# A change to a kernel

A Trainium2 kernel in Tile. Each change is traced through the code before it is run; then its result is given, and at the end why.

## The inputs

From the reference program:

~~~python
D_MODEL = 2048
BATCH = 1
SEQ = 256
DEPTH = 1
CTX_LEN = 256
GRID_W = 64
HG_HEADS = 8
HG_KEY_DIM = 128
HG_VAL_DIM = 128
HG_KEY_WIDTH = HG_HEADS * HG_KEY_DIM
HG_WIDTH = HG_HEADS * HG_VAL_DIM
CONV_CH = D_MODEL - HG_WIDTH
CONV_GROUPS = 8
CONV_WIDTH = 31
CHUNK = 64
D_FF = 5632
FFN_CONV = 3
N_MOD = 6
EPS = 1e-6
LN_EPS = 1e-5
IN_SIZES = (HG_KEY_WIDTH, HG_KEY_WIDTH, HG_KEY_WIDTH, HG_WIDTH, HG_WIDTH, CONV_CH, CONV_CH)
IN_COLS = sum(IN_SIZES)
kernel_name = "hgrn2_conformer_hybrid_dit"
_drawn_inputs = setup_inputs
def setup_inputs(seed: int = 0) -> dict:
    key = jax.random.key(seed)
    ks = jax.random.split(key, 20)
    nrm = lambda k, shape, s: jax.random.normal(k, shape, jnp.float32) * s
    D = D_MODEL
    return {
        "x": nrm(ks[0], (BATCH, SEQ, D), 1.0),
        "c": nrm(ks[1], (BATCH, D), 1.0),
        "ctx": nrm(ks[2], (BATCH, CTX_LEN, D), 1.0),
        "c_ctx": nrm(ks[3], (D,), 1.0),
        "w_mod": nrm(ks[4], (DEPTH, D, N_MOD * D), 0.5 * D ** -0.5),
        "b_mod": nrm(ks[5], (DEPTH, N_MOD * D), 0.02),
        "norm_w": 1.0 + nrm(ks[6], (DEPTH, 4, D), 0.02),
        "w_in": nrm(ks[7], (DEPTH, D, IN_COLS), D ** -0.5),
        "lb_logits": nrm(ks[8], (2, DEPTH, HG_KEY_WIDTH), 1.0),
        "hg_norm_w": 1.0 + nrm(ks[9], (DEPTH, HG_VAL_DIM), 0.02),
        "conv_w": nrm(ks[10], (DEPTH, CONV_WIDTH, CONV_CH), CONV_WIDTH ** -0.5),
        "conv_b": nrm(ks[11], (DEPTH, CONV_CH), 0.02),
        "conv_ln_w": 1.0 + nrm(ks[12], (DEPTH, CONV_CH), 0.02),
        "conv_ln_b": nrm(ks[13], (DEPTH, CONV_CH), 0.02),
        "w_out": nrm(ks[14], (DEPTH, D, D), D ** -0.5),
        "ffn_up": nrm(ks[15], (DEPTH, D, 2 * D_FF), D ** -0.5),
        "ffn_conv_w": nrm(ks[16], (DEPTH, FFN_CONV, FFN_CONV, D_FF), (FFN_CONV * FFN_CONV) ** -0.5),
        "ffn_conv_b": nrm(ks[17], (DEPTH, D_FF), 0.02),
        "ffn_down": nrm(ks[18], (DEPTH, D_FF, D), D_FF ** -0.5),
    }
def setup_inputs(seed=0):
    import zlib
    import numpy as np
    out = dict(_drawn_inputs(seed))
    spreads = {}
    factors = {'ctx': 8.0,
     'c_ctx': 8.0,
     'norm_w': 4.092,
     'hg_norm_w': 22.574,
     'conv_b': 35.286,
     'conv_ln_w': 64.0,
     'conv_ln_b': 64.0,
     'ffn_conv_b': 8.0}
    for name, (base, spread) in spreads.items():
        noise = np.random.default_rng([zlib.crc32(name.encode()), seed]).standard_normal(out[name].shape)
        drawn = base * np.exp(spread * noise) if base else spread * noise
        out[name] = __import__('jax').numpy.asarray(drawn.astype(out[name].dtype))
    for name, factor in factors.items():
        out[name] = (out[name] * factor).astype(out[name].dtype)
    return out
~~~

## The kernel

This version passes the check below. Parts that the changes do not touch are left out, as marked.

~~~python
import numpy as np
import concourse.bacc as bacc
import concourse.bass as bass
import concourse.tile as tile
from concourse import mybir
from concourse.bass_utils import run_bass_kernel_spmd
F32 = mybir.dt.float32
F32R = mybir.dt.float32r
U8 = mybir.dt.uint8
ALU = mybir.AluOpType
AF = mybir.ActivationFunctionType
PSUM = bass.MemoryType.PSUM
P = 128
D = 2048
SEQ = 256
DEPTH = 1
HEADS = 8
HW = 1024
CONVW = 31
DFF = 5632
NFF = DFF // P
KB = D // P
EPS = 1e-6
LN_EPS = 1e-5
TAP = 0.65
ET = mybir.EngineType
P0_ROW = 1
P0_PRIO = 300
P0_X, P0_C = 0, 0
P0_E = 1, 1, 2
GEMV_N = 1
GEMV_CAP = 3
ACT_M = 64
GEMV_H = {"ff": 2, "fb": 0, "q": 1, "b": 1, "a": 0}
GEMV_G = 0.2
GEMV_W = 0.7
WARM2 = 22
G_HEADS = 6
H2_J = 2
P0_ENG = {ET.PE, ET.SP}
Y_DG, Y_CR, Y_CX, Y_O, Y_OT, Y_CT = 18, 7, 6, 2.5, 7, 9
Y_GT, Y_NORM = {2: 14, 3: 14, 4: 5, 5: 5}, 4
WBUF = 2048 + 64
WIDE, NARROW = (0, 0), (16, 16)
LEVELS = (1, 2, 4, 8, 16, 32, 64)
_PCOLS = [
    ("cT", KB),
    ("ccT", KB),
    ("lb", 2 * DEPTH * HEADS),
    ("bmod", 6 * KB),
    ("nw", 4 * KB),
    ("cw", HEADS * CONVW),
    ("cb", HEADS),
    ("lnw", HEADS),
    ("lnb", HEADS),
    ("hgw", 1),
    ("fcw", NFF * 9),
    ("fcb", NFF),
]
_POFF = {}
_n = 0
for _name, _w in _PCOLS:
    _POFF[_name] = (_n, _n + _w)
    _n += _w
NPAR = _n
def _ap(t, off, dims):
    return bass.AP(t.tensor, t.offset + off, [list(t.ap[0])] + [list(d) for d in dims])
class _H2:
    def __init__(self, k, wo, x1):
        self.k, self.nc, self.wo, self.x1 = k, k.nc, wo, x1
        self.ps, self.ht = {}, {}
    def transpose(self, tb, q, dg, bank):
        ps = self.ps[tb, q] = bank("x2T")
        for j in range(4):
            kb = q * 4 + j
            self.nc.tensor.matmul(ps[:, j * P:(j + 1) * P], self.x1[:, tb, kb * P:(kb + 1) * P], dg, start=True,
                                  stop=True)
    def modulate(self, tb, q, act, js=range(4)):
        ps = self.ps[tb, q]
        if 0 in js:
            self.ht[tb, q] = self.wo.tile([P, 4, P], F32, tag="ht2", name="ht2", bufs=3)
        ht = self.ht[tb, q]
        for j in js:
            kb = q * 4 + j
            pv = ps[:, j * P:(j + 1) * P]
            sc, sh = self.k.mc[:, 2, kb:kb + 1], self.k.mc[:, 1, kb:kb + 1]
            if act:
                self.nc.scalar.activation(ht[:, j, :], pv, AF.Identity, scale=sc, bias=sh)
            else:
                self.nc.vector.tensor_scalar(ht[:, j, :], pv, sc, sh, op0=ALU.mult, op1=ALU.add)
    def part(self, i, tb, q):
        return self.k.h2[:, q * 4:(q + 1) * 4, i, tb * P:(tb + 1) * P]
    def hi(self, tb, q):
        self.nc.scalar.copy(self.part(0, tb, q), self.ht[tb, q])
    def lo(self, tb, q):
        self.nc.vector.tensor_sub(self.part(1, tb, q), self.ht.pop((tb, q)), self.part(0, tb, q).bitcast(F32))
class _Kernel:
    def __init__(self, tc, a):
        self.tc = tc
        self.nc = tc.nc
        self.a = a
        self.tasks = {}
        self.due = 0
        self.ms = None
    def raw_tile(self, src, prio=600):
        with self.tc.high_priority(prio):
            raw = self.stg.tile([P, 2048], F32, tag="raw", name="raw", bufs=3)
            self.nc.sync.dma_start(raw, src)
        return raw
    def wtile(self, i, prio=600, hi=None, lo=None):
        src, (oh, ol) = self.srcs[i], self.places[i]
        raw = self.raws.pop(0) if self.raws else self.raw_tile(src, prio)
        with self.tc.high_priority(prio):
            if hi is None:
                hi = self.stg.tile([P, WBUF], F32R, tag="whi", name="whi", bufs=3)[:, oh:oh + 2048]
            self.nc.scalar.copy(hi, raw)
            if lo is None:
                lo = self.stg.tile([P, WBUF], F32R, tag="wlo", name="wlo", bufs=3)[:, ol:ol + 2048]
            self.nc.vector.tensor_sub(lo, raw, hi.bitcast(F32))
        return hi, lo
    def start_stream(self, srcs, places):
        self.srcs = srcs
        self.places = places
        self.raws = []
        self.room = []
        self.pos = 0
        self.nxt = None
        self.prio = 600
    def take(self, ahead=True):
        cur = self.nxt if self.nxt is not None else self.wtile(self.pos)
        self.pos += 1
        self.nxt = None
        if ahead:
            self.stage()
        return cur
    def stage(self):
        room = self.room.pop(0) if self.room else (None, None)
        if self.pos < len(self.srcs):
            self.nxt = self.wtile(self.pos, self.prio, *room)
    def spawn(self, kind, gen):
        old = self.tasks.pop(kind, None)
        if old is not None:
            for _ in old[1]:
                pass
        self.tasks[kind] = [next(gen), gen]
    def tick(self, us):
        for kind in list(self.tasks):
            t = self.tasks[kind]
            t[0] -= us
            while t[0] <= 0:
                w = next(t[1], None)
                if w is None:
                    del self.tasks[kind]
                    break
                t[0] += w
    def finish(self, *kinds):
        for kind in kinds:
            if kind in self.tasks:
                for _ in self.tasks.pop(kind)[1]:
                    pass
    def mm3_w(self, out, hi, lo, xh, xl, kb, start, stop):
        nc = self.nc
        wh = hi[:, kb * P:(kb + 1) * P]
        wl = lo[:, kb * P:(kb + 1) * P]
        nc.tensor.matmul(out, wh, xh, start=start, stop=False)
        nc.tensor.matmul(out, wh, xl, start=False, stop=False)
        nc.tensor.matmul(out, wl, xh, start=False, stop=stop)
    def mm3_x(self, out, hi, lo, xh, xl, kb, start, stop, w=512, tick=True):
        nc = self.nc
        wh = hi[:, kb * w:(kb + 1) * w]
        wl = lo[:, kb * w:(kb + 1) * w]
        nc.tensor.matmul(out, xh, wh, start=start, stop=False)
        nc.tensor.matmul(out, xh, wl, start=False, stop=False)
        nc.tensor.matmul(out, xl, wh, start=False, stop=stop)
        if tick:
            self.tick(w * 3 / 2400)
    def keep_warm(self, n, out, w, x):
        for _ in range(n):
            self.nc.tensor.matmul(out, w, x, start=True, stop=True)
    def mm_tile(self, name="mm"):
        return self.pmm.tile([P, 512], F32, tag="mm", name=name)
    def ax_tile(self, name="ax"):
        return self.pax.tile([P, 512], F32, tag="ax", name=name)
    def par(self, name, i=0, n=1):
        o = _POFF[name][0]
        return self.params[:, o + i:o + i + n]
    def rsqrt(self, out, t):
        self.nc.gpsimd.tensor_tensor(out, t, self.mhalf[:, :out.shape[-1]], op=ALU.pow)
    def order(self, engines=None):
        if self.ms is not None:
            self.ms.__exit__(None, None, None)
        self.ms = None
        if engines:
            self.ms = self.tc.manual_schedule(engines=engines)
            self.ms.__enter__()
    def run(self):
        tc, nc, a = self.tc, self.nc, self.a
        def enter(**kw):
            p = tc.tile_pool(**kw)
            return p, p.__enter__()
        def leave(p):
            p.__exit__(None, None, None)
# ... lines 203 to 208 left out
        self.gemv_list = [(s, kb) for s in (2, 3, 4) for kb in range(KB)]
        win = lambda i, h: a["win"][i, h]
        srcs = []
        for h in range(HEADS):
# ... lines 213 to 221 left out
        self.x0 = self.gp.tile([P, 4, 512], F32, tag="x0", name="x0")
        self.big0 = self.gp.tile([P, 4, 512], F32, name="big0")
        self.big = self.gp.tile([P, 2, 4, 512], F32, tag="big", name="big")
        flat = lambda i: (self.big[:, i - 1] if i else self.big0).rearrange("p b c -> p (b c)")
        self.oT = flat(1).rearrange("p (h t) -> p h t", h=HEADS)
        self.yc = flat(2).rearrange("p (h t) -> p h t", h=HEADS)
        self.new_gacc = lambda: flat(0)
        hTp, self.hTp = enter(name="hTp", bufs=1, side="right")
        self.hT = self.hTp.tile([P, KB, 2, 512], F32R, name="hT")
# ... lines 231 to 253 left out
        self.y_hi = yt.tile([P, KB, SEQ], F32R, name="y_hi")
        y_lo = yt.tile([P, KB - HEADS, SEQ], F32R, name="y_lo")
        y_lo2 = self.gp.tile([P, HEADS, SEQ], F32R, tag="x0", name="y_lo2")
        self.y_lo = [(y_lo2[:, kb, :] if kb < HEADS else y_lo[:, kb - HEADS, :]) for kb in range(KB)]
        for kb in list(range(HEADS, KB)) + list(range(G_HEADS)):
# ... lines 259 to 265 left out
        h2p, h2 = enter(name="h2p", bufs=1, side="right")
        self.h2 = h2.tile([P, KB, 2, SEQ], F32R, name="h2")
        wop, wo = enter(name="wo", bufs=1)
        self.phase2(wo)
        leave(wop)
        leave(ytp)
# ... lines 272 to 274 left out
        self.hid_hi = hid.tile([P, NFF, SEQ], F32R, name="hid_hi")
        self.hid_lo = hid.tile([P, NFF, SEQ], F32R, name="hid_lo")
# ... lines 277 to 289 left out
    def consts(self):
        nc, a, cst = self.nc, self.a, self.cst
        self.params = cst.tile([P, NPAR], F32, name="params")
        nc.sync.dma_start(self.params, a["params"])
        self.ident = cst.tile([P, P], F32, name="ident")
        self.masks = cst.tile([P, 5, 32], U8, name="masks")
        self.onecol = cst.tile([P, 1], F32, name="onecol")
        nc.gpsimd.memset(self.onecol, 1.0)
        self.mhalf = cst.tile([P, 2], F32, name="mhalf")
# ... lines 299 to 301 left out
        mx = cst.tile([P, n], F32, name="lbmx")
# ... lines 303 to 305 left out
        ex = cst.tile([P, DEPTH, n], F32, name="lbex")
# ... lines 307 to 309 left out
        sm = cst.tile([P, n], F32, name="lbsm")
# ... lines 311 to 317 left out
        cum = cst.tile([P, n], F32, name="lbcum")
# ... lines 319 to 321 left out
        self.lb = cst.tile([P, n], F32, name="lbv")
        nc.vector.tensor_sub(self.lb, cum, ex[:, 0, :])
        self.oml = cst.tile([P, n], F32, name="oml")
        nc.vector.tensor_scalar(self.oml, self.lb, -1.0, 1.0, op0=ALU.mult, op1=ALU.add)
        o = _POFF["cT"][0]
        cc = self.params[:, o:o + 2 * KB]
        self.cs = cst.tile([P, 2 * KB], F32, name="cs")
        nc.scalar.activation(self.cs, cc, AF.Sigmoid)
        nc.vector.tensor_mul(self.cs, cc, self.cs)
        self.bsc1 = cst.tile([P, KB], F32, name="bsc1")
        nc.vector.tensor_scalar_add(self.bsc1, self.par("bmod", KB, KB), 1.0)
        self.ab = cst.tile([P, 2, KB, 2], F32, name="ab")
        self.mc = cst.tile([P, 4, KB], F32, name="mc")
    def late_consts(self):
        self.nc.sync.dma_start(self.ident, self.a["ident"])
    def load_masks(self, p0):
        nc, a = self.nc, self.a
        nm = 5 * 32
        mk = p0.tile([P, nm], F32, tag="mk", name="mk")
        nc.sync.dma_start(mk, a["masks"])
        nc.vector.tensor_copy(self.masks.rearrange("p l s -> p (l s)"), mk)
    def phase0(self, p0, px, srcs):
        nc, a = self.nc, self.a
        x0, big = self.x0, self.big
        rstd = p0.tile([P, 4], F32, name="rstd0")
        def load_x(b):
            src = a["x"] if b < 2 else a["ctx"]
            rows = src[0, (b % 2) * P:(b % 2 + 1) * P, :]
            nc.sync.dma_start(x0[:, b, :], rows[:, 0:512])
            nc.sync.dma_start(self.big0[:, b, :], rows[:, 512:1024])
            nc.sync.dma_start(big[:, :, b, :], rows[:, 1024:].rearrange("p (n c) -> p n c", n=2))
        sums = {}
        def square_x(b, i):
            if i == 0:
                sums[b] = self.sm.tile([P, 5], F32, tag="ss5", name="ss5", bufs=4)
            ss = sums[b][:, i:i + 1]
            src = (x0[:, b, :], self.big0[:, b, :], big[:, :, b, :])[i]
            if i == 0 and b:
                junk = p0.tile([P, 512], mybir.dt.bfloat16, tag="mkv", name="junkv")
                nc.vector.scalar_tensor_tensor(junk, src, 1.0 / D, src, op0=ALU.mult, op1=ALU.mult, accum_out=ss)
            else:
                junk = p0.tile([P, 2, 512], mybir.dt.bfloat16, tag="mk", name="junk")
                nc.scalar.activation(junk if i == 2 else junk[:, 0, :], src, AF.Square, scale=D ** -0.5, accum_out=ss)
        def factor_x(b):
            ss = sums[b]
            nc.vector.tensor_scalar(ss[:, 3:4], ss[:, 0:1], ss[:, 1:2], EPS, op0=ALU.add, op1=ALU.add)
            nc.vector.tensor_add(ss[:, 4:5], ss[:, 3:4], ss[:, 2:3])
            self.rsqrt(rstd[:, b:b + 1], ss[:, 4:5])
        def scale_x(b, i):
            x = (x0[:, b, :], self.big0[:, b, :], big[:, :, b, :])[i]
            nc.vector.tensor_scalar_mul(x, x, rstd[:, b:b + 1])
        self.nt = 0
        vps = [self.mm_tile("v") for _ in range(4)]
        vw = self.vx.tile([P, 2, 2, 1024], F32R, tag="vx", name="vw")
        rows = {}
        vt = p0.tile([P, 4, 256], F32, name="vt")
        cz = p0.tile([P, KB, 32], F32, name="cz")
# ... lines 379 to 381 left out
        def gemv_row(q, t):
            if t == 0:
                rows[q] = px.tile([P, 512], F32, tag="row", name="row", bufs=P0_ROW)
            tag, n = (("raw", 3), ("whi", 3), ("wlo", 3))[self.nt % 3]
            self.nt += 1
            w = self.stg.tile([P, 2048 if tag == "raw" else WBUF], F32, tag=tag, name="mraw", bufs=n)[:, 0:2048]
# ... lines 388 to 391 left out
            if t == 3:
                r = p0.tile([P, 512], F32, tag="rows", name="rows")
# ... lines 394 to 396 left out
        def columns(q):
# ... lines 398 to 400 left out
            cv = self.sm.tile([P, 2, 2, 2], F32, tag="cv", name="cv", bufs=2)
            nc.vector.reduce_sum(cv, col.rearrange("p (s j g c) -> p s j c g", s=2, j=2, g=4)[:, :, :, 0:2, :],
                                 axis=mybir.AxisListType.X)
            A = self.ab[:, 1, q * 2:(q + 1) * 2, :]
            B = self.ab[:, 0, q * 2:(q + 1) * 2, :]
# ... lines 406 to 412 left out
        def transpose_x(q):
            for kb in (2 * q, 2 * q + 1):
                tps[kb] = self.ax_tile("xT")
                n, o = divmod(kb * P, 512)
                for b in range(4):
                    src = (x0, self.big0, big[:, 0], big[:, 1])[n][:, b, o:o + P]
                    nc.tensor.transpose(tps[kb][:, b * P:(b + 1) * P], src, self.ident)
        def make_h(q):
            for kb in (2 * q, 2 * q + 1):
                tp = tps.pop(kb)
                ht = p0.tile([P, 512], F32, tag="ht", name="ht", bufs=2)
                for i in range(2):
                    sl = slice(i * 256, (i + 1) * 256)
                    nc.scalar.activation(ht[:, sl], tp[:, sl], AF.Identity, scale=self.ab[:, 1, kb, i:i + 1],
                                         bias=self.ab[:, 0, kb, i:i + 1])
                self.split(self.hT_hi[:, kb, :], self.hT_lo[:, kb, :], ht)
        def v_raw(n, q):
            raw = p0.tile([P, 1024], F32, tag="vraw", name="vraw", bufs=2)
            nc.sync.dma_start(raw, a["wv"][n, q // 2][:, (q % 2) * 1024:(q % 2 + 1) * 1024])
            return raw
        def v_load(n, q):
            self.split(vw[:, n, 0, :], vw[:, n, 1, :], v_raw(n, q))
        def v_part(n, q, ps, b, start, stop):
            for k2 in range(2):
                kb = 2 * q + k2
                self.mm3_x(ps, vw[:, n, 0, :], vw[:, n, 1, :], self.hT_hi[:, kb, b * P:(b + 1) * P],
                           self.hT_lo[:, kb, b * P:(b + 1) * P], k2, start and k2 == 0, stop and k2 == 1)
        def v0(q, b):
            v_part(0, q, vps[b], b, q == 0, q == 7)
        def v1(q, b):
            ps = self.ax_tile("v1")
            v_part(1, q, ps, b, True, True)
            if q:
                v1_add(q, b, ps)
            return ps
        def v1_add(q, b, ps):
            acc = x0[:, b, :]
            if q > 1:
                nc.vector.tensor_add(acc, ps, acc)
                return
            for old, new, sl in ((acc[:, 0:256], acc[:, 0:256], slice(0, 256)),
                                 (vt[:, b, :], vt[:, b, :] if q == 0 else acc[:, 256:512], slice(256, 512))):
                if q == 0:
                    nc.vector.tensor_copy(new, ps[:, sl])
                else:
                    nc.vector.tensor_add(new, ps[:, sl], old)
        def first_x(b):
            tp = self.ax_tile("xT")
            for kb in range(2):
                nc.tensor.transpose(tp[:, kb * P:(kb + 1) * P], x0[:, b, kb * P:(kb + 1) * P], self.ident)
            return tp
        def first_m(b, tp):
            ht = p0.tile([P, 2, P], F32, tag="ht", name="ht", bufs=2)
            for kb in range(2):
                nc.scalar.activation(ht[:, kb, :], tp[:, kb * P:(kb + 1) * P], AF.Identity,
                                     scale=self.ab[:, 1, kb, b // 2:b // 2 + 1], bias=self.ab[:, 0, kb, b // 2:b // 2 + 1])
            return ht
        def first_s(b, ht):
            self.split(self.hT_hi[:, 0:2, b * P:(b + 1) * P], self.hT_lo[:, 0:2, b * P:(b + 1) * P], ht)
        load_x(0)
# ... lines 473 to 496 left out
        def ready_x(b):
            factor_x(b)
            scale_x(b, 0)
        def squares_x(b):
            for i in range(3):
                square_x(b, i)
        ps = v1(0, 0)
# ... lines 504 to 507 left out
        ht = first_m(1, tp)
# ... lines 509 to 513 left out
        ps = v1(0, 1)
        ht = first_m(2, tp)
# ... lines 516 to 521 left out
        ps = v1(0, 2)
# ... lines 523 to 525 left out
        ps = v1(0, 3)
# ... lines 527 to 540 left out
        def step(q, b):
            with self.tc.high_priority(P0_PRIO):
                if b == P0_X:
                    transpose_x(q - 1)
                if b == P0_C:
                    columns(q - 1)
                    make_h(q - 1)
# ... lines 548 to 584 left out
        self.v = self.vx.tile([P, 4, HW], F32, tag="vx", name="v")
# ... lines 586 to 589 left out
    def gemv(self, n):
        self.due = min(self.due + n, len(self.gemv_list))
        for _ in range(min(GEMV_CAP, max(1, round(n)))):
            if self.due < 1 or "cols" in self.tasks:
                break
            self.due -= 1
            self.gemv_tile(*self.gemv_list.pop(0))
    def gemv_tile(self, s, kb):
        nc = self.nc
        w = self.stg.tile([P, 2048], F32, tag="raw", name="graw", bufs=3)
# ... lines 600 to 631 left out
    def gate_rows(self, G, s):
        nc = self.nc
        for q in range(4):
            ps = self.ax_tile("gbc")
            for j in range(4):
                kb = q * 4 + j
                nc.tensor.transpose(ps[:, j * P:(j + 1) * P], self.mc[:, s - 2, kb:kb + 1].to_broadcast([P, P]),
                                    self.ident)
            nc.scalar.copy(G[:, q * 512:(q + 1) * 512], ps)
    def gemm_w(self, key, x, n, late=False):
        hi, lo = self.take()
        ps = self.mm_tile(key)
        wk = lambda w, kb: w[:, kb * P:(kb + 1) * P]
        if late:
            for q in range(KB // 4):
                for i, (w, part) in enumerate(((hi, 0), (lo, 0), (hi, 1))):
                    for kb in range(4 * q, 4 * q + 4):
                        self.nc.tensor.matmul(ps[:, :n], wk(w, kb), x[:, kb, part], start=kb == 0 and i == 0,
                                              stop=kb == KB - 1 and i == 2)
            return ps
        for kb in range(KB):
            self.mm3_w(ps[:, :n], hi, lo, x[:, kb, 0, :n], x[:, kb, 1, :n], kb, kb == 0, kb == KB - 1)
            self.tick(n * 3 / 2400)
        return ps
    def head_gemm(self, h):
        st = {}
        for key, n in (("ff", 512), ("fb", 512), ("q", SEQ)):
            st[key] = self.gemm_w(key, self.hT, n)
            self.gemv(GEMV_H[key] + (1 if h == 0 else 0))
        self.spawn("head", self.head(h, st))
    def head(self, h, st):
        nc, hp = self.nc, self.hp
        FF = self.x0[:, 0:2, :]
        att = self.x0[:, 2:4, :].rearrange("p a (b t) -> p (a b) t", t=SEQ)
        KQ = hp.tile([P, 6, SEQ], F32, tag="KQ", name="KQ")
        K, Q, KC = (KQ[:, 4], KQ[:, 1]), (KQ[:, 3], KQ[:, 2]), (KQ[:, 5], KQ[:, 0])
        for d, key in ((1, "ff"), (0, "fb")):
            i = (0 if d == 1 else 1) * HEADS + h
            nc.scalar.activation(FF[:, d, :], st[key], AF.Sigmoid)
            nc.scalar.activation(FF[:, d, :], FF[:, d, :], AF.Identity, scale=self.oml[:, i:i + 1],
                                 bias=self.lb[:, i:i + 1])
            nc.scalar.activation(_ap(KQ, 4 * SEQ if d else SEQ, [[SEQ if d else -SEQ, 2], [1, SEQ]]),
                                 FF[:, d, :].rearrange("p (a t) -> p a t", a=2), AF.Identity, scale=-1.0,
                                 bias=self.onecol)
        qs = hp.tile([P, SEQ], F32, tag="qs", name="qs")
        nc.scalar.activation(qs, st["q"][:, :SEQ], AF.Sigmoid)
        nc.vector.tensor_mul(qs, st["q"][:, :SEQ], qs)
        ks = hp.tile([P, SEQ], F32, tag="ks", name="ks")
        nc.vector.tensor_add(ks, K[0], K[1])
        nc.vector.tensor_mul(_ap(KQ, 3 * SEQ, [[-SEQ, 2], [1, SEQ]]), FF[:, :, 0:SEQ],
                             qs.unsqueeze(1).to_broadcast([P, 2, SEQ]))
        F = FF.rearrange("p a t -> p (a t)")
        toff, tds, tnext = 0, 512, 0
        kq = [(ks, qs)]
        for m in LEVELS:
            nb = SEQ // m
            if m < 32:
                km = hp.tile([P, SEQ], F32, tag="km", name="km", bufs=5)
                qm = hp.tile([P, SEQ], F32, tag="qm", name="qm", bufs=5)
# ... lines 691 to 705 left out
            else:
                t = lambda d, i: F[:, toff + d * tds + i:toff + d * tds + i + 1]
                for i, o in enumerate(range(0, SEQ, 2 * m)):
                    e0, e1 = slice(o, o + m), slice(o + m, o + 2 * m)
                    for x, e, f in ((Q[0], e0, t(0, 2 * i + 1)), (Q[1], e1, t(1, 2 * i)),
                                    (K[0], e0, t(1, 2 * i + 1)), (K[1], e1, t(0, 2 * i))):
                        nc.scalar.activation(x[:, e], x[:, e], AF.Copy, scale=f)
            nc.vector.tensor_mul(_ap(F, tnext, [[nb // 2, 2], [1, nb // 2]]),
                                 _ap(F, toff, [[tds, 2], [2, nb // 2]]),
                                 _ap(F, toff + 1, [[tds, 2], [2, nb // 2]]))
            toff, tds, tnext = tnext, nb // 2, (512 if m == 1 else tnext + nb)
        te = hp.tile([P, 2], F32, tag="te", name="te")
        nc.vector.tensor_copy(te, _ap(F, toff + 1, [[tds - 1, 2]]))
        n = SEQ - 1
        for d, o, i in ((1, 512 + 512 - 1, -1), (0, SEQ, 1)):
            e = _ap(FF, o, [[i, n]])
            nc.vector.tensor_tensor_scan(e, e, e, 1.0, op0=ALU.mult, op1=ALU.bypass)
        for kc, e in ((KC[0][:, 0:n], FF[:, 1, SEQ + 1:2 * SEQ]), (KC[1][:, 1:SEQ], FF[:, 0, SEQ:SEQ + n])):
            nc.vector.tensor_mul(kc, kc, e)
        yield Y_DG
        def keys(ps, col, k, w, q):
            for b in range(2):
                for j in range(4):
                    i = 4 * b + j
                    nc.tensor.matmul(ps[32 * j:32 * (j + 1), col + b * w:col + (b + 1) * w], k(32 * i), q(32 * i),
                                     start=True, stop=True)
        def level(ps, col, li):
            k, q = kq[li]
            keys(ps, col, lambda o: k[:, o:o + 32], 32,
                 lambda o: q[:, (o ^ 32 if li == 6 else o):(o ^ 32 if li == 6 else o) + 32])
        def part(ps, col):
            return ps[:, col:col + 64].rearrange("p (b t) -> p b t", b=2)
        def choose(li, src):
            nc.vector.copy_predicated(diag, self.masks[:, li, :].unsqueeze(1).to_broadcast([P, 2, 32]), src)
# ... lines 740 to 742 left out
        diag = hp.tile([P, 2, 32], F32, tag="diag", name="diag")
        nc.scalar.copy(diag, part(psd, 0))
        for li in range(4):
            choose(li, part(psd, 64 * (li + 1)))
        yield Y_CR
        psc = self.ax_tile("cr")
        for li in (5, 6):
            level(psc, 384 + 64 * (li - 5), li)
        k, q = kq[7]
        keys(psc, 256, lambda o: k[:, o:o + 32], 64, lambda o: q[:, (o & 128) | (~o & 64):((o & 128) | (~o & 64)) + 64])
        keys(psc, 0, lambda o: K[o // P][:, o:o + 32], P, lambda o: Q[1][:, P:SEQ] if o < P else Q[0][:, 0:P])
        choose(4, part(psc, 384))
        for j in range(4):
            r = slice(32 * j, 32 * (j + 1))
            nc.scalar.copy(_ap(att[r], 32 * (j ^ 1), [[SEQ + P, 2], [1, 32]]), part(psc, 448)[r])
        for p, c in ((0, 64), (64, 0)):
            nc.scalar.copy(_ap(att[p:p + 64], c, [[SEQ + P, 2], [1, 64]]),
                           psc[p:p + 64, 256:384].rearrange("p (b t) -> p b t", b=2))
        nc.scalar.copy(_ap(att, P, [[P, 2], [1, P]]), psc[:, 0:SEQ].rearrange("p (b t) -> p b t", b=2))
        for j in range(4):
            r = slice(32 * j, 32 * (j + 1))
            nc.scalar.copy(_ap(att[r], 32 * j, [[SEQ + P, 2], [1, 32]]), diag[r])
        nc.scalar.activation(Q[0][:, 0:P], Q[0][:, 0:P], AF.Copy, scale=te[:, 0:1])
        nc.scalar.activation(Q[1][:, P:SEQ], Q[1][:, P:SEQ], AF.Copy, scale=te[:, 1:2])
        yield Y_CX
        ps = self.ax_tile("cx")
        for sb in range(2):
# ... lines 770 to 772 left out
        nc.scalar.copy(att[:, 2:4, :], ps.rearrange("p (b t) -> p b t", b=2))
        yield Y_O
        ps = self.ax_tile("o")
        for tb in range(2):
# ... lines 777 to 780 left out
    def readout(self, h, ps):
        nc, hp = self.nc, self.hp
        on = hp.tile([P, SEQ], F32, tag="on", name="on")
        ss = self.sm.tile([P, 2], F32, tag="ss", name="ss", bufs=4)
        rs = self.sm.tile([P, 2], F32, tag="rr", name="rr", bufs=4)
        for tb in range(2):
            nc.scalar.activation(on[:, tb * P:(tb + 1) * P], ps[:, tb * P:(tb + 1) * P], AF.Square,
                                 scale=P ** -0.5, accum_out=ss[:, tb:tb + 1])
        nc.vector.tensor_scalar_add(ss, ss, EPS)
        self.rsqrt(rs, ss)
        for tb in range(2):
            nc.scalar.activation(on[:, tb * P:(tb + 1) * P], ps[:, tb * P:(tb + 1) * P], AF.Copy,
                                 scale=rs[:, tb:tb + 1])
        yield Y_OT
        pt = self.ax_tile("oT")
        for tb in range(2):
            nc.tensor.transpose(pt[:, tb * P:(tb + 1) * P], on[:, tb * P:(tb + 1) * P], self.ident)
        nc.scalar.activation(self.oT[:, h, :], pt[:, 0:SEQ], AF.Copy, scale=self.par("hgw"))
    def conv_gemm(self, j):
        st = {}
        for key in ("b", "a"):
            st[key] = self.gemm_w(key, self.hT, SEQ)
            self.gemv(GEMV_H[key])
        self.spawn("conv", self.conv(j, st))
    def conv(self, j, st):
        nc, hp = self.nc, self.hp
        u = hp.tile([P, SEQ], F32, tag="u", name="u", bufs=2)
        nc.scalar.activation(u, st["b"][:, :SEQ], AF.Sigmoid)
        nc.vector.tensor_mul(u, st["a"][:, :SEQ], u)
        acc = [hp.tile([P, SEQ], F32, tag="acc", name="acc", bufs=2) for _ in range(2)]
        c0 = CONVW // 2
        nc.scalar.activation(acc[0], u, AF.Identity, scale=self.par("cw", j * CONVW + c0), bias=self.par("cb", j))
        nc.gpsimd.memset(acc[1], 0.0)
        for i, k in enumerate([k for k in range(CONVW) if k != c0]):
            o = k - c0
            lo, hi = max(0, -o), min(SEQ, SEQ - o)
            d = acc[i & 1][:, lo:hi]
            nc.vector.scalar_tensor_tensor(d, u[:, lo + o:hi + o], self.par("cw", j * CONVW + k), d,
                                           op0=ALU.mult, op1=ALU.add)
            yield TAP
        nc.vector.tensor_add(acc[0], acc[0], acc[1])
        acc = acc[0]
        self.spawn("norm", self.conv_norm(j, acc))
    def conv_norm(self, j, acc):
        nc, hp = self.nc, self.hp
        yield Y_NORM
        ps = self.ax_tile("ct")
        un = hp.tile([P, SEQ], F32, tag="un", name="un", bufs=1)
        st6 = self.sm.tile([P, 2, 6], F32, tag="st6", name="st6", bufs=2)
        mv = self.sm.tile([P, 2, 2], F32, tag="mv", name="mv", bufs=2)
        for tb in range(2):
            sl = slice(tb * P, (tb + 1) * P)
            nc.tensor.transpose(ps[:, sl], acc[:, sl], self.ident)
        for tb in range(2):
            sl = slice(tb * P, (tb + 1) * P)
            nc.vector.bn_stats(st6[:, tb, :], ps[:, sl])
            nc.vector.bn_aggr(mv[:, tb, :], st6[:, tb, :])
        rs = self.sm.tile([P, 2], F32, tag="rr", name="rr", bufs=4)
        nm = self.sm.tile([P, 2], F32, tag="nm", name="nm", bufs=2)
        nc.vector.tensor_scalar_add(mv[:, :, 1], mv[:, :, 1], LN_EPS)
        self.rsqrt(rs, mv[:, :, 1])
        for tb in range(2):
            sl = slice(tb * P, (tb + 1) * P)
            nc.vector.scalar_tensor_tensor(nm[:, tb:tb + 1], mv[:, tb, 0:1], -1.0, rs[:, tb:tb + 1],
                                           op0=ALU.mult, op1=ALU.mult)
            nc.scalar.activation(un[:, sl], ps[:, sl], AF.Identity, scale=rs[:, tb:tb + 1], bias=nm[:, tb:tb + 1])
        yield Y_CT
        pt = self.ax_tile("cT")
        for tb in range(2):
            sl = slice(tb * P, (tb + 1) * P)
            nc.tensor.transpose(pt[:, sl], un[:, sl], self.ident)
        w, b = self.par("lnw", j), self.par("lnb", j)
        if j == HEADS - 1:
            nc.scalar.activation(self.yc[:, j, :], pt[:, 0:SEQ], AF.Silu, scale=w, bias=b)
        else:
            z = hp.tile([P, SEQ], F32, tag="un", name="z", bufs=1)
            nc.scalar.activation(z, pt[:, 0:SEQ], AF.Identity, scale=w, bias=b)
            nc.scalar.activation(self.yc[:, j, :], z, AF.Sigmoid)
            nc.vector.tensor_mul(self.yc[:, j, :], z, self.yc[:, j, :])
    def split(self, hi, lo, src):
        self.nc.scalar.copy(hi, src)
        self.nc.vector.tensor_sub(lo, src, hi.bitcast(F32))
    def g_gemm(self, h):
        nc = self.nc
        ps = self.gemm_w("g", self.hT, SEQ)
        sg = self.hp.tile([P, SEQ], F32, tag="km", name="sg", bufs=5) if h < G_HEADS else self.yc[:, h, :]
        nc.scalar.activation(sg, ps[:, :SEQ], AF.Silu)
        nc.vector.tensor_mul(self.oT[:, h, :], sg, self.oT[:, h, :])
    def phase2(self, wo):
        nc, a = self.nc, self.a
        x1 = self.vx.tile([P, 2, D], F32, tag="vx", name="x1")
        for tb in range(2):
            nc.sync.dma_start(x1[:, tb, :], a["x"][0, tb * P:(tb + 1) * P, :])
        Y = wo.tile([P, 2, D], F32, name="Y")
        G = wo.tile([P, D], F32, name="G")
        ss = wo.tile([P, 2, 4], F32, name="ss2")
        junk = wo.tile([P, 512], mybir.dt.bfloat16, name="junk2", bufs=1)
        self.gate_rows(G, 2)
        def mm(ps, n, i, kq, ops, tb):
            for k4 in range(4):
                kb = kq * 4 + k4
                self.mm3_x(ps, *ops, self.y_hi[:, kb, tb * P:(tb + 1) * P], self.y_lo[kb][:, tb * P:(tb + 1) * P],
                           k4, i == 0 and k4 == 0, i == 3 and k4 == 3)
        def post(ps, n, tb):
            sl = slice(n * 512, (n + 1) * 512)
            nc.scalar.activation(junk, ps, AF.Square, scale=D ** -0.5, accum_out=ss[:, tb, n:n + 1])
            nc.vector.tensor_mul(Y[:, tb, sl], ps, G[:, sl])
        order = (2, 3, 0, 1)
        for n in range(3):
            ps = [self.mm_tile("wo") for _ in range(2)]
            for i, kq in enumerate(order):
                if n == 2 and i == 3:
                    self.room = [tuple(self.h2[:, k:k + 4].rearrange("p k i t -> p (k i t)") for k in (h, h + 4))
                                 for h in (0, 8)]
                    wroom = self.gp.tile([P, 2, 2048], F32R, tag="big", name="wroom")
                    self.room += [(None, None), (wroom[:, 0], wroom[:, 1])]
                ops = self.take()
                for tb in range(2):
                    mm(ps[tb], n, i, kq, ops, tb)
                self.gemv(GEMV_W)
            for tb in range(2):
                post(ps[tb], n, tb)
        part = wo.tile([P, 2], F32, name="part2")
        nc.vector.reduce_sum(part, ss[:, :, 0:3], axis=mybir.AxisListType.X)
        nc.vector.tensor_scalar_add(part, part, EPS)
        self.x1d = self.tc.dram_tile([2, P, D], F32, name="x1d")
        ps = [self.mm_tile("wo") for _ in range(2)]
        ops = []
        for i, kq in enumerate(order):
            ops.append(self.take())
            mm(ps[0], 3, i, kq, ops[i], 0)
            if i == 0:
                while self.gemv_list:
                    self.finish("cols")
                    self.gemv(1)
        self.order({ET.PE, ET.Activation, ET.DVE})
        self.raws += [self.raw_tile(self.srcs[self.pos + i]) for i in (1, 2)]
        h2 = _H2(self, wo, x1)
        chain = self.residual(wo, x1, Y, G, ps[0], ss, part, junk, 0)
        next(chain)
        next(chain)
        next(chain)
        self.finish("cols")
        for i in range(3):
            mm(ps[1], 3, i, order[i], ops[i], 1)
        dg = next(chain)
        h2.transpose(0, 0, dg, self.ax_tile)
        h2.transpose(0, 1, dg, self.ax_tile)
        mm(ps[1], 3, 3, order[3], ops[3], 1)
        h2.transpose(0, 2, dg, self.ax_tile)
        h2.transpose(0, 3, dg, self.ax_tile)
        h2.modulate(0, 0, 0)
        h2.modulate(0, 1, 1)
        h2.hi(0, 1)
        h2.hi(0, 0)
        chain = self.residual(wo, x1, Y, G, ps[1], ss, part, junk, 1)
        next(chain)
        h2.modulate(0, 2, 1)
        next(chain)
        h2.hi(0, 2)
        next(chain)
        h2.lo(0, 0)
        h2.modulate(0, 3, 1)
        h2.hi(0, 3)
        self.keep_warm(WARM2, self.mm_tile("warm"), self.y_hi[:, 0, 0:P], ops[3][0][:, 0:512])
        dg = next(chain)
        h2.lo(0, 1)
        h2.lo(0, 2)
        for q in range(4):
            h2.transpose(1, q, dg, self.mm_tile)
        h2.modulate(1, 0, 0)
        h2.modulate(1, 1, 1, range(0, H2_J))
        h2.hi(1, 0)
        h2.modulate(1, 1, 1, range(H2_J, 4))
        h2.lo(0, 3)
        h2.lo(1, 0)
        h2.hi(1, 1)
        h2.modulate(1, 2, 0)
        h2.lo(1, 1)
        h2.modulate(1, 3, 1)
        h2.hi(1, 2)
        h2.lo(1, 2)
        h2.hi(1, 3)
        h2.lo(1, 3)
        self.order({ET.PE})
    def residual(self, wo, x1, Y, G, ps, ss, part, junk, tb):
        nc = self.nc
        tile1 = lambda name, n=1, bufs=4: wo.tile([P, n], F32, tag=name, name=name, bufs=bufs)
        nc.scalar.activation(junk, ps, AF.Square, scale=D ** -0.5, accum_out=ss[:, tb, 3:4])
        st, rs = tile1("st2"), tile1("rs2")
        nc.vector.tensor_add(st, ss[:, tb, 3:4], part[:, tb:tb + 1])
        self.rsqrt(rs, st)
        nc.vector.tensor_mul(Y[:, tb, 1536:2048], ps, G[:, 1536:2048])
        yield
        s3 = tile1("s3", 4, 2)
        for n in range(4):
            sl = slice(n * 512, (n + 1) * 512)
            nc.vector.scalar_tensor_tensor(x1[:, tb, sl], Y[:, tb, sl], rs, x1[:, tb, sl], op0=ALU.mult, op1=ALU.add)
            nc.scalar.activation(junk, x1[:, tb, sl], AF.Square, scale=D ** -0.5, accum_out=s3[:, n:n + 1])
        nc.sync.dma_start(self.x1d[tb], x1[:, tb, :])
        yield
        st, rs, t = tile1("st2"), tile1("rs2"), tile1("st3", 2)
        nc.vector.tensor_scalar(t[:, 0:1], s3[:, 0:1], s3[:, 1:2], s3[:, 2:3], op0=ALU.add, op1=ALU.add)
        nc.vector.tensor_scalar(st, s3[:, 3:4], t[:, 0:1], EPS, op0=ALU.add, op1=ALU.add)
        self.rsqrt(rs, st)
        yield
        dg = wo.tile([P, P], F32, tag="dg2", name="dg2", bufs=2)
        nc.vector.tensor_scalar_mul(dg, self.ident, rs)
        yield dg
    def phase3(self, up):
        nc = self.nc
        for j in range(NFF):
            ps = self.gemm_w("gate", self.h2, SEQ, j == 0)
            ge = self.gate_conv(up, j, ps)
            if j == 0:
                self.settle()
            self.prio = 600 if j else 0
            ps = self.gemm_w("val", self.h2, SEQ)
            self.prio = 600
            hd = up.tile([P, SEQ], F32, tag="hd", name="hd")
            nc.vector.tensor_mul(hd, ps[:, :SEQ], ge)
            self.split(self.hid_hi[:, j, :], self.hid_lo[:, j, :], hd)
    def settle(self):
        ps = self.ax_tile("warm")
        for i in range(4):
            self.nc.tensor.transpose(ps[:, i * P:(i + 1) * P], self.ident, self.ident)
        self.keep_warm(3, ps, self.h2[:, 0, 0, 0:P], self.h2[:, 0].rearrange("p i t -> p (i t)"))
    def gate_conv(self, up, j, ps):
        nc = self.nc
        g = up.tile([P, 4, 64], F32, tag="gate", name="gate")
        acc = up.tile([P, 4, 64], F32, tag="gacc3", name="gacc3")
        psv = ps[:, :SEQ].rearrange("p (r c) -> p r c", r=4)
        nc.scalar.copy(g, psv)
        nc.scalar.activation(acc, psv, AF.Identity, scale=self.par("fcw", j * 9 + 4), bias=self.par("fcb", j))
        taps = [(dy, dx) for dy in (-1, 0, 1) for dx in (-1, 0, 1) if dy or dx]
        for dy, dx in taps:
            r0, r1 = max(0, -dy), min(4, 4 - dy)
            c0, c1 = max(0, -dx), min(64, 64 - dx)
            o = acc[:, r0:r1, c0:c1]
            nc.vector.scalar_tensor_tensor(o, g[:, r0 + dy:r1 + dy, c0 + dx:c1 + dx],
                                           self.par("fcw", j * 9 + (dy + 1) * 3 + dx + 1), o,
                                           op0=ALU.mult, op1=ALU.add)
        ge = up.tile([P, SEQ], F32, tag="ge", name="ge")
        nc.scalar.activation(ge, acc.rearrange("p r c -> p (r c)"), AF.Gelu)
        return ge
    def phase4(self, dn):
        nc, a = self.nc, self.a
        x1 = dn.tile([P, 2, D], F32, name="x1r")
        Y = dn.tile([P, 2, D], F32, name="Y4")
        ss = dn.tile([P, 2, 4], F32, name="ss4")
        self.new_gacc = lambda: dn.tile([P, D], F32, tag="gacc", name="gacc4")
        self.gemv_list = [(5, kb) for kb in range(KB)]
        NQ = NFF // 4
        G, late = None, []
        def mm(kq, ops, tb):
            for k4 in range(4):
                kb = kq * 4 + k4
                self.mm3_x(ps[tb], *ops, self.hid_hi[:, kb, tb * P:(tb + 1) * P],
                           self.hid_lo[:, kb, tb * P:(tb + 1) * P], k4, kb == 0, kb == NFF - 1)
        for n in range(4):
            ps = [self.mm_tile("dn") for _ in range(2)]
            for kq in range(NQ):
                if n == 3 and kq == NQ - 2:
# ... lines 1044 to 1052 left out
                if not self.gemv_list and not self.tasks and G is None:
                    G = dn.tile([P, D], F32, tag="gacc", name="G4")
                    self.gate_rows(G, 5)
                    for tb in range(2):
                        nc.sync.dma_start(x1[:, tb, :], self.x1d[tb])
                        for w in late:
                            nc.vector.tensor_mul(Y[:, tb, w], Y[:, tb, w], G[:, w])
            if n == 3:
                rs = dn.tile([P, 2], F32, name="rs4")
                st = dn.tile([P, 2], F32, name="st4")
                part = dn.tile([P, 2], F32, name="part4")
                nc.vector.reduce_sum(part, ss[:, :, 0:3], axis=mybir.AxisListType.X)
                nc.vector.tensor_scalar_add(part, part, EPS)
            sl = slice(n * 512, (n + 1) * 512)
            for tb in range(2):
                junk = dn.tile([P, 512], F32, tag="junk", name="junk4")
                nc.scalar.activation(junk, ps[tb], AF.Square, scale=D ** -0.5, accum_out=ss[:, tb, n:n + 1])
                if n == 3:
                    nc.vector.tensor_add(st[:, tb:tb + 1], part[:, tb:tb + 1], ss[:, tb, 3:4])
                    self.rsqrt(rs[:, tb:tb + 1], st[:, tb:tb + 1])
                if G is None:
                    nc.vector.tensor_copy(Y[:, tb, sl], ps[tb])
# ... lines 1075 to 1078 left out
        for tb in range(2):
            for n in range(4):
                sl = slice(n * 512, (n + 1) * 512)
                nc.vector.scalar_tensor_tensor(Y[:, tb, sl], Y[:, tb, sl], rs[:, tb:tb + 1], x1[:, tb, sl],
                                               op0=ALU.mult, op1=ALU.add)
                nc.sync.dma_start(a["out"][0, tb * P:(tb + 1) * P, sl], Y[:, tb, sl])
def _col_tiles(w):
    c = w.shape[1] // P
    return np.ascontiguousarray(w.reshape(KB, P, c, P).transpose(2, 1, 0, 3)).reshape(c, P, KB * P)
def _row_tiles(w):
    k, c = w.shape
    t = w.reshape(k // 512, 4, P, c // 512, 512).transpose(3, 0, 2, 1, 4)
    return np.ascontiguousarray(t).reshape(c // 512, k // 512, P, 2048)
def _cols(v):
    v = v.reshape(v.shape[:-1] + (v.shape[-1] // P, P))
    return np.moveaxis(v, -1, 0).reshape(P, -1)
def _pack(inputs):
    w_mod, w_in = inputs["w_mod"][0], inputs["w_in"][0]
# ... lines 1097 to 1101 left out
    a["wm2"] = np.stack([np.ascontiguousarray(w_mod[:, s * D:(s + 1) * D]).reshape(KB, P, D) for s in range(2, 6)])
    sl = lambda i: w_in[:, i * HW:(i + 1) * HW]
    a["wv"] = _row_tiles(sl(3))
    a["win"] = np.stack([_col_tiles(sl(i)) for i in (1, 2, 0, 4, 5, 6)])
# ... lines 1106 to 1122 left out
    }
    a["params"] = np.ascontiguousarray(np.concatenate([parts[n] for n, _ in _PCOLS], axis=1))
    i = np.arange(P)
    a["ident"] = np.eye(P, dtype=np.float32)
    a["masks"] = np.ascontiguousarray(np.stack(
        [((i[:, None] % 32 // (2 * m) == i[None, :32] // (2 * m)) & (i[:, None] % 32 // m != i[None, :32] // m))
         .astype(np.float32) for m in LEVELS[:5]], axis=1)).reshape(P, -1)
    return a
def kernel(**inputs):
    nc = bacc.Bacc("TRN2", target_bir_lowering=False, num_devices=1, dynamic_dma_scratch_size=1024)
    inputs = {k: np.asarray(v) for k, v in inputs.items()}
    arrays = {f"in_{k}_dram": v for k, v in _pack(inputs).items()}
    aps = {k[3:-5]: nc.dram_tensor(k, v.shape, mybir.dt.from_np(v.dtype), kind="ExternalInput").ap()
           for k, v in arrays.items()}
    aps["out"] = nc.dram_tensor("out_0_dram", (1, SEQ, D), F32, kind="ExternalOutput").ap()
    with tile.TileContext(nc) as tc:
        _Kernel(tc, aps).run()
    r = run_bass_kernel_spmd(nc, [arrays], core_ids=[0])
    return r.results[0]["out_0_dram"]
~~~

## The check

Each version is built for the chip and then run in the instruction-level simulator with its race detector on. The run must end, and the outputs must be finite and agree with the reference within bounds. A version can fail by a data race, a semaphore race, a deadlock, NaN or inf, wrong values, a read of memory that it has not written, or a refusal by the build. The simulator fills memory that was never written with NaN and refuses most reads of bytes that still belong to an earlier tile. Tile gives a tile its slot at its first write; tiles of one tag take their slots in the order in which the code first writes them, while other ready work may be reordered; a deadlock over slots is found when the kernel is built.

## Change 1, to the kernel above

~~~diff
--- before.py
+++ after.py
@@ -34,7 +34,7 @@
 GEMV_H = {"ff": 2, "fb": 0, "q": 1, "b": 1, "a": 0}
 GEMV_G = 0.2
 GEMV_W = 0.7
-WARM2 = 22
+WARM2 = 7
 G_HEADS = 6
 H2_J = 2
 P0_ENG = {ET.PE, ET.SP}
@@ -78,7 +78,7 @@
     def modulate(self, tb, q, act, js=range(4)):
         ps = self.ps[tb, q]
         if 0 in js:
-            self.ht[tb, q] = self.wo.tile([P, 4, P], F32, tag="ht2", name="ht2", bufs=3)
+            self.ht[tb, q] = self.wo.tile([P, 4, P], F32, tag="ht2", name="ht2", bufs=5)
         ht = self.ht[tb, q]
         for j in js:
             kb = q * 4 + j
@@ -900,6 +900,19 @@
                 self.gemv(GEMV_W)
             for tb in range(2):
                 post(ps[tb], n, tb)
+        xy = wo.tile([P, 3, 4], F32, name="xy")
+        for n in range(4):
+            nc.scalar.activation(junk, x1[:, 1, n * 512:(n + 1) * 512], AF.Square, scale=D ** -0.5,
+                                 accum_out=xy[:, 0, n:n + 1])
+        for n in range(3):
+            sl = slice(n * 512, (n + 1) * 512)
+            nc.vector.scalar_tensor_tensor(self.junkv(wo), Y[:, 1, sl], 2.0 / D, x1[:, 1, sl], op0=ALU.mult,
+                                           op1=ALU.mult, accum_out=xy[:, 1, n:n + 1])
+            nc.scalar.activation(junk, Y[:, 1, sl], AF.Square, scale=D ** -0.5, accum_out=xy[:, 2, n:n + 1])
+        xyp = wo.tile([P, 3], F32, name="xyp")
+        nc.vector.reduce_sum(xyp[:, 0:1], xy[:, 0, :], axis=mybir.AxisListType.X)
+        nc.vector.tensor_scalar_add(xyp[:, 0:1], xyp[:, 0:1], EPS)
+        nc.vector.reduce_sum(xyp[:, 1:3], xy[:, 1:3, 0:3], axis=mybir.AxisListType.X)
         part = wo.tile([P, 2], F32, name="part2")
         nc.vector.reduce_sum(part, ss[:, :, 0:3], axis=mybir.AxisListType.X)
         nc.vector.tensor_scalar_add(part, part, EPS)
@@ -933,34 +946,37 @@
         h2.modulate(0, 1, 1)
         h2.hi(0, 1)
         h2.hi(0, 0)
-        chain = self.residual(wo, x1, Y, G, ps[1], ss, part, junk, 1)
+        chain = self.residual2(wo, x1, Y, G, ps[1], ss, part, junk, 1, xy, xyp)
         next(chain)
         h2.modulate(0, 2, 1)
-        next(chain)
         h2.hi(0, 2)
-        next(chain)
-        h2.lo(0, 0)
-        h2.modulate(0, 3, 1)
-        h2.hi(0, 3)
         self.keep_warm(WARM2, self.mm_tile("warm"), self.y_hi[:, 0, 0:P], ops[3][0][:, 0:512])
         dg = next(chain)
+        h2.transpose(1, 0, dg, self.mm_tile)
+        h2.modulate(0, 3, 1, range(0, H2_J))
+        next(chain)
+        h2.transpose(1, 1, dg, self.mm_tile)
+        h2.modulate(1, 0, 0)
+        h2.hi(1, 0)
+        h2.modulate(1, 1, 1)
+        h2.hi(1, 1)
+        h2.modulate(0, 3, 1, range(H2_J, 4))
+        next(chain)
+        h2.transpose(1, 2, dg, self.mm_tile)
+        h2.lo(0, 0)
+        next(chain)
+        h2.transpose(1, 3, dg, self.mm_tile)
+        h2.lo(1, 0)
+        h2.modulate(1, 2, 0)
+        h2.hi(1, 2)
+        h2.hi(0, 3)
         h2.lo(0, 1)
-        h2.lo(0, 2)
-        for q in range(4):
-            h2.transpose(1, q, dg, self.mm_tile)
-        h2.modulate(1, 0, 0)
-        h2.modulate(1, 1, 1, range(0, H2_J))
-        h2.hi(1, 0)
-        h2.modulate(1, 1, 1, range(H2_J, 4))
-        h2.lo(0, 3)
-        h2.lo(1, 0)
-        h2.hi(1, 1)
-        h2.modulate(1, 2, 0)
         h2.lo(1, 1)
         h2.modulate(1, 3, 1)
-        h2.hi(1, 2)
+        h2.hi(1, 3)
+        h2.lo(0, 2)
         h2.lo(1, 2)
-        h2.hi(1, 3)
+        h2.lo(0, 3)
         h2.lo(1, 3)
         self.order({ET.PE})
     def residual(self, wo, x1, Y, G, ps, ss, part, junk, tb):
@@ -987,6 +1003,42 @@
         dg = wo.tile([P, P], F32, tag="dg2", name="dg2", bufs=2)
         nc.vector.tensor_scalar_mul(dg, self.ident, rs)
         yield dg
+    def junkv(self, wo):
+        return wo.tile([P, 512], mybir.dt.bfloat16, tag="junkv2", name="junkv2")
+    def residual2(self, wo, x1, Y, G, ps, ss, part, junk, tb, xy, xyp):
+        nc = self.nc
+        tile1 = lambda name, n=1, bufs=4: wo.tile([P, n], F32, tag=name, name=name, bufs=bufs)
+        sls = [slice(n * 512, (n + 1) * 512) for n in range(4)]
+        nc.scalar.activation(junk, ps, AF.Square, scale=D ** -0.5, accum_out=ss[:, tb, 3:4])
+        st, rs = tile1("st2"), tile1("rs2")
+        nc.vector.tensor_mul(Y[:, tb, sls[3]], ps, G[:, sls[3]])
+        nc.vector.tensor_add(st, ss[:, tb, 3:4], part[:, tb:tb + 1])
+        self.rsqrt(rs, st)
+        nc.scalar.activation(junk, Y[:, tb, sls[3]], AF.Square, scale=D ** -0.5, accum_out=xy[:, 2, 3:4])
+        nc.vector.scalar_tensor_tensor(self.junkv(wo), Y[:, tb, sls[3]], 2.0 / D, x1[:, tb, sls[3]], op0=ALU.mult,
+                                       op1=ALU.mult, accum_out=xy[:, 1, 3:4])
+        t = tile1("st3", 2)
+        nc.vector.tensor_add(t[:, 0:1], xy[:, 1, 3:4], xyp[:, 1:2])
+        nc.vector.tensor_scalar(t[:, 1:2], xy[:, 2, 3:4], xyp[:, 2:3], rs, op0=ALU.add, op1=ALU.mult)
+        st, rs2 = tile1("st2"), tile1("rs2")
+        nc.vector.tensor_scalar(st, t[:, 1:2], t[:, 0:1], rs, op0=ALU.add, op1=ALU.mult)
+        nc.vector.tensor_scalar(st, st, xyp[:, 0:1], EPS, op0=ALU.add, op1=ALU.max)
+        self.rsqrt(rs2, st)
+        def add(n):
+            nc.vector.scalar_tensor_tensor(x1[:, tb, sls[n]], Y[:, tb, sls[n]], rs, x1[:, tb, sls[n]], op0=ALU.mult,
+                                           op1=ALU.add)
+        yield
+        add(0)
+        dg = wo.tile([P, P], F32, tag="dg2", name="dg2", bufs=2)
+        nc.vector.tensor_scalar_mul(dg, self.ident, rs2)
+        yield dg
+        add(1)
+        yield
+        add(2)
+        yield
+        add(3)
+        nc.sync.dma_start(self.x1d[tb], x1[:, tb, :])
+        yield
     def phase3(self, up):
         nc = self.nc
         for j in range(NFF):
~~~

### Trace

1. The diff, hunk by hunk.
- `WARM2` 22 to 7: repeats of one matmul into the PSUM tile `warm`.
- tag `ht2`, 2048 bytes a slot: bufs 3 to 5.
- `phase2`, before `part`: new tiles `xy` [P,3,4] and `xyp` [P,3]; sums over x1 and Y for tb 1, through `junk` and a new tag `junkv2` [P,512] bf16.
- the tb 1 chain becomes `residual2`; transposes, modulates, `hi` and `lo` are reordered.
- new `junkv` and `residual2`: tags `st2`, `rs2`, `st3`, `dg2`, columns of `xy`, in-place adds on x1, DMA to `x1d[1]`.

2. `keep_warm` with 7. Each repeat has start=True and stop=True, into a tile that nobody reads. Its operands are `y_hi` and `ops[3]`. The `room` list gives the four n=3 weights: h2 k 0-7, h2 k 8-15, ordinary stage tiles, then `wroom`. So `ops[3]` lies in `wroom`, not in h2, and the `hi` writes do not touch it. The count has only a timing effect.

3. Space. Bytes per partition: gp x0 8192 + big0 8192 + big 16384 = 32768; h2 16·2·256·4 = 32768; y_hi 16384 + y_lo 8192 = 24576; vx 16384; stg 3·8192 + 6·8448 = 75264. The params have 921 columns, 3684 bytes; with ident, masks and small constants about 5500; sm about 700. Subtotal 187960. In wo: Y 16384, G 8192, junk 1024, ht2 5·2048 = 10240, dg2 1024, junkv2 1024, small tiles about 700: 38588. Total about 226548. The active size is 229376, and the kernel asks for a DMA scratch of 1024, leaving 228352. About 1.8 KB remains. Tiles allocated in `gemv_tile`, `mod_cols` and `run` are partly left out, so small additions there cannot be formed; the printed part fits.

4. New sums before `part`. Does Y[:,1,0:1536] exist? `post(ps[tb], n, tb)` for n = 0, 1, 2 writes those three slices, and the new loop runs n = 0..2. x1[:,1,:] comes from the DMA at the top, 4 slices read. `xy[:,0,0:4]`, `xy[:,1,0:3]` and `xy[:,2,0:3]` are written; the reductions read `xy[:,0,:]` and `xy[:,1:3,0:3]`, exactly these 10 columns. Column 3 of rows 1 and 2 is not read here. Outputs [P,1] and [P,2] match the shapes. No NaN fill is read.

5. Operand legality. `scalar_tensor_tensor` has two fp32 SBUF tensors starting on partition 0, an immediate 2.0/D, a bf16 output and an fp32 accumulator, the form `square_x` uses with a bf16 `junkv`. The pair `xyp[:, 2:3]`, `rs` are both fp32, so they have the same dtype, as the Trainium skill's Vector engine page requires of two [P,1] scalars. `self.ident` times `rs2` is SBUF on both sides. The gpsimd `rsqrt` touches only SBUF, within the skill's PSUM rule.

6. Algebra. The wanted value is mean((x + rs·Y)²) + EPS. `xy[:,0]` gives Σx²/D, `xy[:,1]` gives 2ΣxY/D, `xy[:,2]` gives ΣY²/D. Then t1 = ΣY²/D·rs; st = (t1 + t0)·rs = rs²ΣY²/D + 2rsΣxY/D; plus `xyp[:,0]`, which already has EPS. `ALU.max` with EPS only guards. All four slices enter: 0-2 through xyp, 3 through column 3. Are `t[:,0:1]` and `t[:,1:2]` read after writing? Both are written two instructions earlier. The ΣxY term uses x1 before `add(n)`; slice 3 is read before `add(0)`, and slices 0-2 in `phase2`. The values come out the same up to rounding.

7. Generator steps. Yields: after `rsqrt(rs2)`; `dg` after add(0); after add(1); after add(2); after add(3) with the DMA. The caller has five `next` calls, the second taking dg. transpose(1,q) reads x1 columns 512q to 512q+511. (1,0) comes after add(0), (1,1) after add(1), (1,2) after add(2), (1,3) after add(3). No transpose is written ahead of its add. The DMA to `x1d[1]` follows all adds.

8. Small tags. `st2` and `rs2`, bufs 4: two in `residual` and two in `residual2`, four in all. `st3` takes two of four, `dg2` two of two. `junkv2` has one slot, and all four uses are DVE writes that nothing reads, so each slot is freed in order.

9. `ht2` slots under the fixed PE, ACT, DVE order. First writes: #1 (0,0), #2 (0,1), #3 (0,2), #4 (0,3) half, #5 (1,0). That fills five. #6 is `h2.modulate(1, 1, 1)` on ACT, and the first release, `h2.lo(0, 0)`, is written later. Can this close a cycle? On DVE, between modulate(1,0) and lo(0,0), stands only add(2), which needs rs, Y and x1. lo(0,0) needs hi(0,0), which ACT issued long before. Modulate(1,0) needs transpose(1,0), and that needs dg and add(0). Nothing on that path needs ACT work behind #6. ACT stalls, then takes the slot of #1.

10. #7 is `h2.modulate(1, 2, 0)` on DVE, and `h2.lo(0, 1)` stands behind it on the same queue. Does #7 need the slot of #2? Before it come lo(0,0) and lo(1,0), two releases; #6 uses one and #7 can take (1,0)'s, since slots come from a free pool, not a fixed rotation. lo(1,0) needs hi(1,0), which ACT issued before #6. #8, (1,3) on ACT, has lo(0,1) and lo(1,1) ahead in the text; lo(1,1) needs hi(1,1), before #8 on ACT. Even lo(0,1) alone suffices. So the count stays at five or below.

11. PSUM tiles. `vps` shows that the mm tag holds at least four at once. From the n=3 pair: ps0, ps1, warm, then (1,0), (1,1), (1,2), (1,3). With four banks, (1,1) reuses ps0, (1,2) reuses ps1, whose readers (ACT Square, DVE mul) come before the first yield, and (1,3) reuses warm. PE waits on nothing behind it. Bank (0,3) in the ax tag is held longer, to the second half of modulate(0,3), which stands behind #6 on ACT; the next ax tile is `settle` in `phase3`. No loop.

12. Coverage of h2. `hi` runs for (0,0),(0,1),(0,2),(1,0),(1,1),(1,2),(0,3),(1,3); `lo` for all eight, each after its `hi`. (0,3) has js 0-1 then 2-3 before `hi(0, 3)`. `self.ht.pop` occurs once per key. The h2 regions that served as weights are last read by mm(ps[1]), issued on PE before any `hi`, and Tile adds the wait.

13. Weighing. Values, scalars and tile contents hold. The riskiest new access is #7's slot, closed by `h2.lo(1, 0)` just ahead of `h2.modulate(1, 2, 0)`; #6 is closed by the DVE line `h2.lo(0, 0)`. Remaining doubt is the SBUF margin of about 1.8 KB with unseen small tiles, and slot choice if it were a rotation, which would make D. The forecast is a pass.

Verdict before the run: it passes the check (chance of passing: 77 in 100).

### Result

The version passed the check. It also gave the right result on a Trainium2 chip.

## Why change 1 passed

A near version was refused by the build:

~~~text
ValueError: Not enough space for pool "wo" with 41.59375 kb per partition, max_allocated=0 in MemoryType.SB. There was 39.25 kb per partition left
  Pool allocated at kernel.py:200
  line 1191, in kernel: _Kernel(tc, aps).run()
  line 289, in run: leave(cpool)
  line 202, in leave: p.__exit__(None, None, None)
~~~

From that version to this one:

~~~diff
--- before.py
+++ after.py
@@ -79,5 +79,5 @@
         ps = self.ps[tb, q]
         if 0 in js:
-            self.ht[tb, q] = self.wo.tile([P, 4, P], F32, tag="ht2", name="ht2", bufs=7)
+            self.ht[tb, q] = self.wo.tile([P, 4, P], F32, tag="ht2", name="ht2", bufs=5)
         ht = self.ht[tb, q]
         for j in js:
~~~

The tightest point is SBUF space. The near version differs only in `bufs=7` against `bufs=5` for tag `ht2`. Its message gives pool "wo" 41.59375 kb against 39.25 kb left. A [P, 4, P] fp32 tile takes 2 KiB a partition, so `bufs=5` brings the pool to 37.59375 kb and leaves 1.65625 kb. That the pool must fit in what is left is the message's rule.

The printed tiles give the same sum: Y 16384, G 8192, junk 1024, ht2 10240, dg2 1024, junkv2 1024 and small tiles padded to 32 bytes 608, together 38496 bytes, which is 37.59375 kb.

Five slots must then serve eight tiles on fixed queues. The sixth, `h2.modulate(1, 1, 1)`, waits on ACT for `h2.lo(0, 0)`. That DVE line needs `h2.hi(0, 0)`, already ahead on ACT, and only `add(2)` stands between it and `h2.modulate(1, 0, 0)`. `h2.lo(1, 0)` frees another slot ahead of `h2.modulate(1, 2, 0)`, and `h2.lo(0, 1)` and `h2.lo(1, 1)` stand ahead of `h2.modulate(1, 3, 1)`. The slot order is read from the code. The passing build shows that it closes.

The expanded sum of squares equals the old one up to rounding, and each `add(n)` precedes the transpose that reads its columns.

The trace in hindsight. The forecast was right. Steps 3, 9 and 10 decided it, by the real cause.

Step 3's estimates are slightly off. "Total about 226548" has the pool at 38588 bytes, where the message and the tiles give 38496. "About 1.8 KB remains", repeated in step 13, is 1696 bytes by the message.

Step 6, "Both are written two instructions earlier", is false: `t[:, 1:2]` is written by the instruction directly before its read.

Step 11 guessed four mm banks, since the pool's size is left out. Step 3 left unseen lines out of its sum. The pass settles the space and slot doubts for this build, and the chip run gave the right result.

To carry over. When a change raises a tag's `bufs` and adds tiles to a nearly full pool, add up every tile with its 32-byte padding. Then, under a fixed engine order, check that each tile beyond the slot count has its release reachable without work queued behind its own first write.
